# A change to a kernel

A Trainium2 kernel in Tile. Each change is traced through the code before it is run; then its result is given, and at the end why.

## The inputs

From the reference program:

~~~python
D_MODEL = 1024
BATCH = 1
SEQ = 512
DEPTH = 1
DEC_BATCH = 8
DEC_SEQ = 4
PAST_LEN = 4096
PAGE_SIZE = 128
LRU_WIDTH = D_MODEL // 2
LRU_HEADS = 8
LRU_HEAD_DIM = LRU_WIDTH // LRU_HEADS
LRU_CONV = 4
LRU_C = 8.0
SC_WIDTH = D_MODEL // 2
SC_CONV = 3
SSM_WIDTH = D_MODEL // 2
SSM_GROUP = 16
SSM_GROUPS = SSM_WIDTH // SSM_GROUP
SSM_STATE = 64
N_BRANCH = 3
D_FF = 4 * D_MODEL
N_IN = 2 * LRU_WIDTH + 3 * SC_WIDTH + SSM_WIDTH + N_BRANCH * D_MODEL
SPLITS = [LRU_WIDTH, 2 * LRU_WIDTH, 2 * LRU_WIDTH + SC_WIDTH, 2 * LRU_WIDTH + 2 * SC_WIDTH,
          2 * LRU_WIDTH + 3 * SC_WIDTH, 2 * LRU_WIDTH + 3 * SC_WIDTH + SSM_WIDTH]
ALPHA = (2 * DEPTH) ** 0.25
BETA = (8 * DEPTH) ** -0.25
LN_EPS = 1e-5
kernel_name = "hybrid_rglru_shortconv_s5_step"
F32 = jnp.float32
_first_inputs = setup_inputs
_narrow_inputs = setup_inputs
~~~

The reference program's inputs, by name, type and shape:

~~~text
x_prompt: float32 [1, 512, 1024]
x_sample: float32 [8, 4, 1024]
state_lru_conv: float32 [1, 8, 3, 512]
state_lru_h: float32 [1, 8, 512]
state_sconv: float32 [1, 8, 2, 512]
state_ssm_re: float32 [1, 8, 32, 64]
state_ssm_im: float32 [1, 8, 32, 64]
w_in: float32 [1, 1024, 6144]
conv_a_w: float32 [1, 4, 512]
conv_a_b: float32 [1, 512]
gate_x_w: float32 [1, 8, 64, 64]
gate_x_b: float32 [1, 512]
gate_a_w: float32 [1, 8, 64, 64]
gate_a_b: float32 [1, 512]
lru_lambda: float32 [1, 512]
conv_b_w: float32 [1, 3, 512]
ssm_a_re: float32 [1, 32, 64]
ssm_a_im: float32 [1, 32, 64]
ssm_log_dt: float32 [1, 32, 64]
ssm_b_re: float32 [1, 32, 64, 16]
ssm_b_im: float32 [1, 32, 64, 16]
ssm_c_re: float32 [1, 32, 16, 64]
ssm_c_im: float32 [1, 32, 16, 64]
ssm_d: float32 [1, 512]
glu_w: float32 [1, 512, 512]
glu_b: float32 [1, 512]
proj_a: float32 [1, 512, 1024]
proj_b: float32 [1, 512, 1024]
proj_c: float32 [1, 512, 1024]
w_out: float32 [1, 1024, 1024]
ln1_g: float32 [1, 1024]
ln1_b: float32 [1, 1024]
mlp_up: float32 [1, 1024, 4096]
mlp_down: float32 [1, 4096, 1024]
ln2_g: float32 [1, 1024]
ln2_b: float32 [1, 1024]
~~~

## The kernel

This version passes the check below. Parts that the changes do not touch are left out, as marked.

~~~python
import math
from contextlib import ExitStack
import numpy as np
import concourse.bass as bass
import concourse.tile as tile
from concourse import mybir
from concourse._compat import with_exitstack
from concourse.masks import make_identity
F32 = mybir.dt.float32
F32R = mybir.dt.float32r
I32 = mybir.dt.int32
AF = mybir.ActivationFunctionType
ALU = mybir.AluOpType
MUL, ADD, SUB = ALU.mult, ALU.add, ALU.subtract
D = 1024
NB, NS = 8, 4
TS = NB * NS
TP = 512
T = TS + TP
H2 = T // 2
HA = TS + TP // 2
HB = TP // 2
KT = D // 128
NCH = T // 4
ALPHA = 2.0 ** 0.25
EPS = 1e-5
MAGIC = 12582912.0
DFF = 4096
NG = DFF // 512
RAHEAD = 2
W2 = 1
AH1 = 4
CP = {}
# ... lines 34 to 39 left out
NCP = _o
ST = {"lc": 0, "lh": 108, "sc": 144, "sr": 216, "si": 360}
NST = 504
def z_blocks():
    us = [20, 21, 22, 23]
    xy = [b for c in range(4) for b in (c, 4 + c)]
    sb = [8, 9, 10, 11]
    cs = [b for c in range(4) for b in (12 + c, 16 + c)]
    return us, xy, sb, cs
@with_exitstack
def kernel_body(ctx: ExitStack, tc: tile.TileContext, I, O):
    nc = tc.nc
    V, S, G, PE = nc.vector, nc.scalar, nc.gpsimd, nc.tensor
    const = ctx.enter_context(tc.tile_pool(name="const", bufs=1))
    slot = ctx.enter_context(tc.tile_pool(name="slot", bufs=14))
    rawp = ctx.enter_context(tc.tile_pool(name="rawp", bufs=3))
    wp = ctx.enter_context(tc.tile_pool(name="wp", bufs=4))
    tp_ = ctx.enter_context(tc.tile_pool(name="tmp", bufs=4))
    small = ctx.enter_context(tc.tile_pool(name="small", bufs=6))
    psb = ctx.enter_context(tc.tile_pool(name="psb", bufs=4, space=bass.MemoryType.PSUM))
    ph1 = ExitStack()
    s1 = ph1.enter_context(tc.tile_pool(name="s1", bufs=1))
    s2 = ph1.enter_context(tc.tile_pool(name="s2", bufs=2))
    def stile(dt=F32, shape=(128, 4, T), name="s"):
        return slot.tile(list(shape), dt, tag="s", name=name)
    def ttile(n=T, name="t"):
        return tp_.tile([128, n], F32, tag="t", name=name)
    def big():
        return psb.tile([128, 2, 512], F32, tag="big", name="big")
    def flat(ps):
        return ps[:, :, 0:H2]
    def two(ap):
        return ap.rearrange("p (h n) -> p h n", h=2)
    NSUB = I["w"].shape[0]
    wst = {"raw": 0, "sub": 0, "r": {}, "hl": {}, "wp2": None, "cnt": -1, "ahead": 2}
    def w_load(i):
        r = rawp.tile([128, 1024], F32, tag="raw", name="raw")
        nc.sync.dma_start(out=r, in_=I["w"][i])
        wst["r"][i] = r
    def w_raw(i):
        while wst["raw"] <= min(i + RAHEAD, NSUB - 1):
            w_load(wst["raw"])
            wst["raw"] += 1
    def w_split(i):
        w_raw(i)
        r = wst["r"].pop(i)
        pool = wp
        if wst["wp2"] is not None:
            wst["cnt"] += 1
            if wst["cnt"] % (4 + W2) >= 4:
                pool = wst["wp2"]
        h = pool.tile([128, 1024], F32R, tag="wh", name="wh")
        l = pool.tile([128, 1024], F32R, tag="wl", name="wl")
        S.copy(h, r)
        V.tensor_tensor(l, r, h.bitcast(F32), op=SUB)
        wst["hl"][i] = (h, l)
    def wget(i, ahead=None):
        ahead = wst["ahead"] if ahead is None else ahead
        while wst["sub"] <= min(i + ahead, NSUB - 1):
            w_split(wst["sub"])
            wst["sub"] += 1
        return wst["hl"].pop(i)
    cur = [0]
    def wnext(ahead=None):
        r = wget(cur[0], ahead)
        cur[0] += 1
        return r
    def mm3(pairs, first, last, wh, wl, xh, xl):
        for oi, (w, x) in enumerate(((wh, xh), (wh, xl), (wl, xh))):
            for out, a, b in pairs:
                PE.matmul(out, w, x[:, a:b], start=first and oi == 0, stop=last and oi == 2)
    HALVES = ((0, H2), (H2, T))
    PHALVES = ((0, HA), (HA, T))
    def outs_flat(ps):
        return [(ps[:, h, 0:H2], h * H2, (h + 1) * H2) for h in range(2)]
    def outs_p(ps):
        return [(ps[:, 0, 0:HA], 0, HA), (ps[:, 1, TS:HA], HA, T)]
    warm = const.tile([128, 1], F32, name="warm")
    V.memset(warm, 0.0)
    S.activation(warm, warm, AF.Tanh)
    xr = [stile(name="xraw") for _ in range(2)]
    xh = [stile(F32R, name="xh") for _ in range(2)]
    xl = [stile(F32R, name="xl") for _ in range(2)]
    cp = const.tile([128, NCP], F32, name="cp")
    gw = const.tile([128, 2, 4, 128], F32, name="gw")
    def C(n, a=0, b=None):
        o, w = CP[n]
        return cp[:, o + a:o + (w if b is None else b)]
    st = const.tile([128, NST], F32, name="st")
    st_lc = st[:, 0:108].rearrange("p (c b k) -> p c b k", c=4, b=9)
# ... lines 130 to 133 left out
    UW = 384
    wu = {}
    for q in range(4):
        r = rawp.tile([128, 1024], F32, tag="raw", name="raw")
        if q == 0:
            for e in range(2):
                nc.sync.dma_start(out=xr[0][:, e], in_=I["xT"][:, e])
                nc.sync.dma_start(out=r[:, e * UW:(e + 1) * UW], in_=I["w"][q, :, e * UW:(e + 1) * UW])
        else:
            nc.sync.dma_start(out=xr[q // 2][:, 2 * (q % 2):2 * (q % 2) + 2], in_=I["xT"][:, 2 * q:2 * q + 2])
            nc.sync.dma_start(out=r[:, 0:2 * UW], in_=I["w"][q, :, 0:2 * UW])
        h = wp.tile([128, 1024], F32R, tag="wh", name="wh")
        l = wp.tile([128, 1024], F32R, tag="wl", name="wl")
        for e in range(2):
            k = 2 * q + e
            xv, xhv, xlv = (t[k // 4][:, k % 4] for t in (xr, xh, xl))
            ws = slice(e * UW, (e + 1) * UW)
            S.copy(xhv, xv)
            V.tensor_copy(h[:, ws], r[:, ws])
            V.tensor_tensor(l[:, ws], r[:, ws], h[:, ws].bitcast(F32), op=SUB)
            V.tensor_tensor(xlv, xv, xhv.bitcast(F32), op=SUB)
        wu[q] = (h, l)
    wst["raw"] = wst["sub"] = cur[0] = 4
    nc.sync.dma_start(out=cp, in_=I["cp"])
    nc.sync.dma_start(out=gw, in_=I["gw"])
    ident = const.tile([128, 128], F32, name="ident")
    make_identity(nc, ident)
    def X(k):
        return xh[k // 4][:, k % 4], xl[k // 4][:, k % 4]
    U = stile(shape=(128, 16, NCH), name="U")
    us_t = stile(shape=(128, 4, 4, NCH), name="us_t")
    def us_evac(ct, ps):
        for h in range(2):
            src = ps[:, h, 0:H2].rearrange("p (n s) -> p s n", s=4)
            dst = us_t[:, ct, :, h * (NCH // 2):(h + 1) * (NCH // 2)]
            (S.copy if h else V.tensor_copy)(dst, src)
    ups = [big() for _ in range(3)]
    for q in range(4):
        h, l = wu[q]
        for k2 in range(2):
            k = 2 * q + k2
            a, b = X(k)
            for ct in range(3):
                sl = slice(k2 * UW + ct * 128, k2 * UW + ct * 128 + 128)
                mm3(outs_flat(ups[ct]), k == 0, k == KT - 1, h[:, sl], l[:, sl], a, b)
    for ct in range(3):
        us_evac(ct, ups[ct])
    def tt(e, o, a, b, op):
        e.tensor_tensor(o, a, b, op=op)
    def ts(e, o, a, s0, s1_, op0, op1=None):
        if op1 is None:
            e.tensor_scalar(o, a, s0, None, op0=op0)
        else:
            e.tensor_scalar(o, a, s0, s1_, op0=op0, op1=op1)
    def ptile(n, name, dt=F32):
        return const.tile([128, n], dt, name=name)
    scr = {"o": 0}
    def stemp(n):
        o = scr["o"]
        scr["o"] += n
        return scr["t"][:, o:o + n]
    def precise_exp(dst, v, n, name):
        k = stemp(n)
        r = stemp(n)
        ii = ptile(n, name + "i", I32)
        ts(V, r, v, -87.0, 88.0, ALU.max, ALU.min)
        ts(V, k, r, 1.4426950408889634, MAGIC, MUL, ADD)
        ts(V, k, k, MAGIC, None, SUB)
        V.scalar_tensor_tensor(r, k, -0.693359375, r, op0=MUL, op1=ADD)
        V.scalar_tensor_tensor(r, k, 2.12194440e-4, r, op0=MUL, op1=ADD)
        cs = [1.0 / math.factorial(i) for i in range(8)]
        ts(V, dst, r, cs[7], cs[6], MUL, ADD)
        for c in cs[5::-1]:
            tt(V, dst, dst, r, MUL)
            ts(V, dst, dst, c, None, ADD)
        ts(V, ii, k, 127.0, 8388608.0, ADD, MUL)
        tt(V, dst, dst, ii.bitcast(F32), MUL)
    P = {}
    def params():
        scr["t"] = stile(shape=(128, 2176), name="scr")
        ev = stemp(20)
        ex = stemp(20)
        V.tensor_copy(ev[:, 0:16], C("ldt"))
        V.scalar_tensor_tensor(ev[:, 16:20], C("lam"), -1.0, C("lam"), op0=MUL, op1=ALU.min)
        precise_exp(ex, ev, 20, "e0")
        step, e = ex[:, 0:16], ex[:, 16:20]
# ... lines 220 to 232 left out
        V.scalar_tensor_tensor(sp, sp, 2.0, sq, op0=MUL, op1=ADD)
# ... lines 234 to 251 left out
        ts(V, kk, angf, 2.0 / math.pi, MAGIC, MUL, ADD)
        ts(V, kk, kk, MAGIC, None, SUB)
        c1 = float(np.float32(int(math.pi / 2 * 2048) / 2048.0))
        c2_ = math.pi / 2 - c1
# ... lines 256 to 261 left out
        sn = const.tile([128, 8, 16], F32, name="sn")
        cn = const.tile([128, 8, 16], F32, name="cn")
# ... lines 264 to 292 left out
        A_r = const.tile([128, 16, 4], F32, name="A_r")
        A_i = const.tile([128, 16, 4], F32, name="A_i")
        F_r = const.tile([128, 16, 4], F32, name="F_r")
        F_i = const.tile([128, 16, 4], F32, name="F_i")
        u1, u2 = stemp(16), stemp(16)
        def cmul(orr, oi, ar, ai, br, bi):
            tt(V, u1, ar, br, MUL)
            tt(V, u2, ai, bi, MUL)
            tt(V, orr, u1, u2, SUB)
            tt(V, u1, ar, bi, MUL)
            tt(V, u2, ai, br, MUL)
            tt(V, oi, u1, u2, ADD)
# ... lines 305 to 351 left out
    Y = stile(shape=(128, 16, NCH), name="Y")
    zc = stile(shape=(128, 4, 4, NCH), name="zc")
    SU = {}
    ssr = const.tile([128, 16, NB], F32, name="ssr")
    ssi = const.tile([128, 16, NB], F32, name="ssi")
    def ssm_pre(u):
        j0 = 2 * u
        bc = s1.tile([128, 2, 4, 32], F32, tag="bc", name="bc", bufs=2)
        nc.sync.dma_start(out=bc, in_=I["bc"][:, j0:j0 + 2])
        wt = s1.tile([128, 2, 2, 4, 32], F32, tag="wt", name="wt")
        oo = s2.tile([128, 2, 2, 4, 32], F32, tag="oo", name="oo")
        t1 = s1.tile([128, 2, 4, 32], F32, tag="xc", name="sp1")
        t2 = s1.tile([128, 2, 4, 32], F32, tag="xd", name="sp2")
        nci = s2.tile([128, 2, 32], F32, tag="nci", name="nci")
        sh = [128, 2, 4, 32]
        def cb(x):
            return x[:, j0:j0 + 2].unsqueeze(3).to_broadcast(sh)
        def bb(i):
            return bc[:, :, i].unsqueeze(2).to_broadcast(sh)
# ... lines 371 to 386 left out
    def ssm_a(u):
        q = SU[u]
        wt, bc, nci = q["wt"], q["bc"], q["nci"]
        pb = big()
# ... lines 391 to 395 left out
        W = s1.tile([128, 2, 2, 128], F32, tag="W", name="W")
# ... lines 397 to 401 left out
        M = s1.tile([128, 2, 128], F32, tag="M", name="M")
# ... lines 403 to 414 left out
    def ssm_b(u):
        q = SU[u]
        W = q["W"]
        j0 = 2 * u
        sps = []
        pb = big()
# ... lines 421 to 427 left out
        sr, si = sps[0][:, :, NB:], sps[1][:, :, NB:]
        er, ei = P["E_r"][:, j0:j0 + 2], P["E_i"][:, j0:j0 + 2]
        X_ = s1.tile([128, 2, 2, 128], F32, tag="X", name="X")
        a = s1.tile([128, 2, 128], F32, tag="xa", name="xa")
        b = s1.tile([128, 2, 128], F32, tag="xb", name="xb")
        c = s1.tile([128, 2, 128], F32, tag="xc", name="xc")
        d = s1.tile([128, 2, 128], F32, tag="xd", name="xd")
# ... lines 435 to 444 left out
        HP = s2.tile([128, 2, 2, 137], F32, tag="HP", name="HP")
# ... lines 446 to 457 left out
    def ssm_c(u):
        q = SU.pop(u)
        M, oo, HP = q["M"], q["oo"], q["HP"]
        b = big()
        y = b[:, 0, 0:2 * NCH].rearrange("p (j n) -> p j n", j=2)
        for j in range(2):
            PE.matmul(y[:, j], M[:, j], U[:, 2 * u + j], start=True, stop=False)
            PE.matmul(y[:, j], oo[:, 0, j].rearrange("p s c -> p (s c)"), HP[:, 0, j, 0:NCH], start=False, stop=False)
            PE.matmul(y[:, j], oo[:, 1, j].rearrange("p s c -> p (s c)"), HP[:, 1, j, 0:NCH], start=False, stop=True)
        S.activation(Y[:, 2 * u:2 * u + 2], y, AF.Gelu_apprx_tanh)
    def z_move(jj):
        for s in range(4):
            nc.sync.dma_start(out=zc[32 * jj:32 * jj + 32, :, s], in_=Y[32 * s:32 * s + 32, jj:16:4])
    def ssm_state():
# ... lines 472 to 475 left out
        a = s1.tile([128, 16, NB], F32, tag="xa", name="fa")
        b = s1.tile([128, 16, NB], F32, tag="xb", name="fb")
# ... lines 478 to 485 left out
    def z_tile(outs):
        h, l = wnext()
        for k in range(KT):
            a, b = X(k)
            sl = slice(k * 128, k * 128 + 128)
            mm3(outs, k == 0, k == KT - 1, h[:, sl], l[:, sl], a, b)
    ps = big()
# ... lines 493 to 495 left out
    def u_move(jj):
        for sx in range(4):
            nc.sync.dma_start(out=U[32 * sx:32 * sx + 32, jj:16:4], in_=us_t[32 * jj:32 * jj + 32, :, sx])
    SL, SH_, SSC = C("slc"), C("slh"), C("ssc")
# ... lines 500 to 503 left out
    def a_conv(ct, ps):
# ... lines 505 to 512 left out
        def w(k):
            return C("caw", 4 * k + ct, 4 * k + ct + 1)
        acc = ttile(568, "cacc")
        V.tensor_scalar(acc, xp[:, 0:568], w(0), C("cab", ct, ct + 1), op0=MUL, op1=ADD)
        for k in (1, 2):
            V.scalar_tensor_tensor(acc, xp[:, k:568 + k], w(k), acc, op0=MUL, op1=ADD)
        xc = ttile(T, "xc")
        V.scalar_tensor_tensor(xc[:, 0:TS].rearrange("p (b s) -> p b s", b=NB), xs[:, :, 3:7], w(3),
                               acc[:, 0:56].rearrange("p (b k) -> p b k", b=NB)[:, :, 0:4], op0=MUL, op1=ADD)
        V.scalar_tensor_tensor(xc[:, TS:T], xp[:, 59:571], w(3), acc[:, 56:568], op0=MUL, op1=ADD)
        xcs[ct] = xc
    def a_gate(ct):
        xc = xcs.pop(ct)
        hb, c2 = P["hb"], P["c2"]
        tx = ttile(T, "tx")
        for g in range(2):
            ps = big()
            for o, a, b in outs_flat(ps):
                PE.matmul(o, gw[:, g, ct], xc[:, a:b], start=True, stop=True)
            if g == 0:
                S.activation(two(tx), flat(ps), AF.Tanh, bias=hb[:, ct:ct + 1], scale=0.5)
                V.scalar_tensor_tensor(bx[:, ct], tx, 1.0, xc, op0=ADD, op1=MUL)
            else:
                ta = ttile(T, "ta")
                S.activation(two(ta), flat(ps), AF.Tanh, bias=hb[:, 4 + ct:5 + ct], scale=0.5)
                S.activation(aT[:, ct], ta, AF.Tanh, bias=c2[:, ct:ct + 1], scale=c2[:, ct:ct + 1])
    AQ = {}
    def a_sqrt():
        AQ["q"] = stile(name="q")
        S.activation(AQ["q"], aT, AF.Sqrt, scale=-1.0)
    def a_coef(ct):
        r = ttile(T, "r")
        ts(G, r, aT[:, ct], -1.0, 1.0, MUL, ADD)
        V.reciprocal(r, r)
        ts(G, aT[:, ct], r, 2.0, -1.0, MUL, ADD)
        tt(V, r, r, AQ["q"][:, ct], MUL)
        tt(V, bx[:, ct], bx[:, ct], r, MUL)
    def a_scan():
        tm = s1.tile([128, 4, NB], F32, tag="tm", name="tm")
        prev = C("slh").rearrange("p (c b) -> p c b", c=4)
        for s in range(4):
            tt(V, tm, aT[:, :, s:TS:4], prev, MUL)
            prev = bx[:, :, s:TS:4]
            tt(V, prev, tm, prev, ADD)
        S.copy(st_lh[:, :, 0:NB], prev)
        for ct in range(4):
            V.tensor_tensor_scan(bx[:, ct, TS:T], aT[:, ct, TS:T], bx[:, ct, TS:T], 0.0, op0=MUL, op1=ADD)
        S.copy(st_lh[:, :, NB:NB + 1], bx[:, :, T - 1:T])
        AQ["ah"], AQ["al"] = stile(F32R, name="ah"), stile(F32R, name="al")
    def a_out(ct):
        ah, al = AQ["ah"], AQ["al"]
        tt(V, gy[:, ct], gy[:, ct], bx[:, ct], MUL)
        S.copy(ah[:, ct], gy[:, ct])
        tt(V, al[:, ct], gy[:, ct], ah[:, ct].bitcast(F32), SUB)
    side = {}
    def at(i, f, *a):
        side.setdefault(i, []).append((f, a))
    def run_side(i):
        for f, a in side.pop(i, []):
            f(*a)
    U0 = 13
# ... lines 574 to 590 left out
    for ct in range(4):
        ps = big()
        z_tile(outs_p(ps))
        a_conv(ct, ps)
        run_side(ti)
        ti += 1
        ps = big()
        z_tile(outs_flat(ps))
        S.activation(two(gy[:, ct]), flat(ps), AF.Gelu_apprx_tanh)
        run_side(ti)
        ti += 1
    sbt = stile(name="sbt")
    for ct in range(4):
        ps = big()
        z_tile(outs_flat(ps))
        S.copy(two(sbt[:, ct]), flat(ps))
        run_side(ti)
        ti += 1
    bh, bl = stile(F32R, name="bh"), stile(F32R, name="bl")
    for ct in range(4):
        ps = big()
        z_tile(outs_p(ps))
        sc = ttile(T, "sc")
        S.copy(sc[:, 0:TS], ps[:, 0, 0:TS])
        S.copy(two(sc[:, TS:T]), ps[:, :, TS:HA])
        run_side(ti)
        ti += 1
        ps = big()
        z_tile(outs_p(ps))
        up = ttile(562, "up")
        us_ = up[:, 0:48].rearrange("p (b k) -> p b k", b=NB)
        V.tensor_copy(us_[:, :, 0:2], SSC[:, 16 * ct:16 * ct + 16].rearrange("p (b k) -> p b k", b=NB))
        V.memset(up[:, 48:50], 0.0)
        tt(V, us_[:, :, 2:6], ps[:, 0, 0:TS].rearrange("p (b s) -> p b s", b=NB),
           sc[:, 0:TS].rearrange("p (b s) -> p b s", b=NB), MUL)
        tt(V, two(up[:, 50:562]), ps[:, :, TS:HA], two(sc[:, TS:T]), MUL)
        S.copy(st_sc[:, ct, 0:NB], us_[:, :, 4:6])
        S.copy(st_sc[:, ct, NB], up[:, 560:562])
        def w(k):
            return C("cbw", 4 * k + ct, 4 * k + ct + 1)
        acc = ttile(560, "bacc")
        V.tensor_scalar(acc, up[:, 0:560], w(0), None, op0=MUL)
        V.scalar_tensor_tensor(acc, up[:, 1:561], w(1), acc, op0=MUL, op1=ADD)
        vv = ttile(T, "vv")
        V.scalar_tensor_tensor(vv[:, 0:TS].rearrange("p (b s) -> p b s", b=NB), us_[:, :, 2:6], w(2),
                               acc[:, 0:48].rearrange("p (b k) -> p b k", b=NB)[:, :, 0:4], op0=MUL, op1=ADD)
        V.scalar_tensor_tensor(vv[:, TS:T], up[:, 50:562], w(2), acc[:, 48:560], op0=MUL, op1=ADD)
        tt(V, vv, vv, sbt[:, ct], MUL)
        S.copy(bh[:, ct], vv)
        tt(V, bl[:, ct], vv, bh[:, ct].bitcast(F32), SUB)
        run_side(ti)
        ti += 1
    m = [stile(name="m") for _ in range(2)]
    def k4(ps_outs, W, c, kh, kl):
        h, l = W
        for k in range(4):
            sl = slice(k * 256 + c * 128, k * 256 + c * 128 + 128)
            mm3(ps_outs, k == 0, k == 3, h[:, sl], l[:, sl], kh[:, k], kl[:, k])
    def merge(kh, kl, first, out=None):
        nonlocal ti
        W = None
        for mt in range(8):
            g = big()
            z_tile(outs_flat(g))
            if mt % 2 == 0:
                W = wnext()
            p = big()
            k4(outs_flat(p), W, mt % 2, kh, kl)
            th = ttile(T, "th")
            S.activation(two(th), flat(g), AF.Tanh, scale=0.5)
            dst = m[mt // 4][:, mt % 4]
            if first:
                V.scalar_tensor_tensor(two(dst), two(th), 1.0, flat(p), op0=ADD, op1=MUL)
            else:
                V.scalar_tensor_tensor(two(th), two(th), 1.0, flat(p), op0=ADD, op1=MUL)
                tt(G if out is None else V, dst, dst, th, ADD)
            if out is not None:
                hd, ld = (t[mt // 4][:, mt % 4] for t in out)
                S.mul(hd, dst, 0.5)
                V.scalar_tensor_tensor(ld, dst, 0.5, hd.bitcast(F32), op0=MUL, op1=SUB)
            run_side(ti)
            ti += 1
    merge(bh, bl, True)
    merge(AQ["ah"], AQ["al"], False)
    for i in sorted(side):
        run_side(i)
    ph1.close()
    wst["wp2"] = ctx.enter_context(tc.tile_pool(name="wp2", bufs=W2))
    wst["ahead"] = 2 + W2
    zf = zc.rearrange("p c s n -> p c (s n)")
    zh, zl = stile(F32R, name="zh"), stile(F32R, name="zl")
    for ct in range(4):
        S.copy(zh[:, ct], zf[:, ct])
        tt(V, zl[:, ct], zf[:, ct], zh[:, ct].bitcast(F32), SUB)
    ch, cl = stile(F32R, name="ch"), stile(F32R, name="cl")
    W = None
    for ct in range(4):
        if ct % 2 == 0:
            W = wnext()
        ps = big()
        k4(outs_flat(ps), W, ct % 2, zh, zl)
        th = ttile(T, "th")
        S.activation(two(th), flat(ps), AF.Tanh, bias=P["hb"][:, 8 + ct:9 + ct], scale=0.5)
        V.scalar_tensor_tensor(th, th, 1.0, zf[:, ct], op0=ADD, op1=MUL)
        tv = th.rearrange("p (s n) -> p n s", s=4)
        cv, dv = (t[:, ct].rearrange("p (n s) -> p n s", s=4) for t in (ch, cl))
        S.mul(cv, tv, 0.5)
        V.scalar_tensor_tensor(dv, tv, 0.5, cv.bitcast(F32), op0=MUL, op1=SUB)
    mh = [stile(F32R, name="mh") for _ in range(2)]
    ml = [stile(F32R, name="ml") for _ in range(2)]
    merge(ch, cl, False, (mh, ml))
    nc.sync.dma_start(out=O["st"], in_=st)
    x1 = [stile(name="x1") for _ in range(2)]
    for a in range(2):
        nc.sync.dma_start(out=x1[a][:, :, 0:HA], in_=I["xT"][:, 4 * a:4 * a + 4, 0:HA])
    xtok = stile(shape=(128, 2, 1024), name="xtok")
    nc.sync.dma_start(out=xtok, in_=I["xB"].rearrange("(t p) d -> p t d", t=2))
    x1h = [stile(F32R, name="x1h") for _ in range(2)]
    x1l = [stile(F32R, name="x1l") for _ in range(2)]
    def pair_ap(t, mp, a, b):
        return t[mp // 2][:, 2 * (mp % 2):2 * (mp % 2) + 2, a:b]
    TOK = ((0, 32), (32, 160), (160, 288), (288, 416), (416, 544))
    L = {}
    epst = const.tile([128, 1], F32, name="epst")
    V.memset(epst, EPS)
    l1g = const.tile([128, 8], F32, name="l1g")
    ts(V, l1g, C("l1g"), -0.5, None, MUL)
    def ln_T(t):
        c0, c1 = TOK[t]
        n = c1 - c0
        tp = big()
        for ft in range(8):
            o = 128 * (ft % 4)
            PE.transpose(tp[0:n, ft // 4, o:o + 128], x1[ft // 4][:, ft % 4, c0:c1], ident)
        bs = small.tile([128, 2, 6], F32, tag="bs", name="bs")
        for h in range(2):
            V.bn_stats(bs[0:n, h], tp[0:n, h])
        L[t] = [n, tp, bs]
    def ln_rstd(n, bs):
        mv = small.tile([128, 2], F32, tag="mv", name="mv")
        V.bn_aggr(mv[0:n], bs[0:n])
        rs = small.tile([128, 4], F32, tag="rs", name="rs")
        v, y, q, nm = (rs[0:n, i:i + 1] for i in range(4))
        mu = mv[0:n, 0:1]
        S.activation(y, mv[0:n, 1:2], AF.Sqrt, bias=epst[0:n])
        ts(V, v, mv[0:n, 1:2], EPS, None, ADD)
        V.reciprocal(y, y)
        V.scalar_tensor_tensor(q, y, v, y, op0=MUL, op1=MUL)
        V.scalar_tensor_tensor(y, q, 3.0, y, op0=SUB, op1=MUL)
        return mu, y, nm
    def ln1_N(t):
        n, tp, bs = L[t]
        mu, y, nm = ln_rstd(n, bs)
        V.scalar_tensor_tensor(nm, mu, -1.0, y, op0=MUL, op1=MUL)
        xn = stile(shape=(128, 2, 512), name="xn")
        S.activation(xn[0:n], tp[0:n], AF.Identity, bias=nm, scale=y)
        L[t] = [n, xn]
    def ln1_B(t):
        n, xn = L.pop(t)
        c0, c1 = TOK[t]
        tq = big()
        for ft in range(8):
            o = 128 * (ft % 4)
            PE.transpose(tq[:, ft // 4, o:o + n], xn[0:n, ft // 4, o:o + 128], ident[0:n, 0:n])
        for ft in range(8):
            o = 128 * (ft % 4)
            dst, src = x1[ft // 4][:, ft % 4, c0:c1], tq[:, ft // 4, o:o + n]
            if ft % 2:
                S.activation(dst, src, AF.Identity, bias=C("l1b", ft, ft + 1), scale=l1g[:, ft:ft + 1])
            else:
                V.tensor_scalar(dst, src, l1g[:, ft:ft + 1], C("l1b", ft, ft + 1), op0=MUL, op1=ADD)
        for a in range(2):
            S.copy(x1h[a][:, :, c0:c1], x1[a][:, :, c0:c1])
            tt(G, x1l[a][:, :, c0:c1], x1[a][:, :, c0:c1], x1h[a][:, :, c0:c1].bitcast(F32), SUB)
    def kmm(outs, W, nk, kw, c, xs, k0, K):
        h, l = W
        for k in range(nk):
            sl = slice(k * kw + c, k * kw + c + 128)
            kk = k0 + k
            mm3(outs, kk == 0, kk == K - 1, h[:, sl], l[:, sl], xs[0][kk // 4][:, kk % 4], xs[1][kk // 4][:, kk % 4])
    def tokmm(out, W, xs, k0, K, c0, first):
        h, l = W
        for k in range(2):
            kk = k0 + k
            xa, xb = (x[kk // 4][:, kk % 4, c0:c0 + 128] for x in xs)
            sl = slice(512 * k, 512 * k + 512)
            for oi, (x, w) in enumerate(((xa, h), (xa, l), (xb, h))):
                PE.matmul(out, x, w[:, sl], start=first and kk == 0 and oi == 0, stop=kk == K - 1 and oi == 2)
    def wo_A():
        for mp in range(4):
            ps = big()
            for e in range(2):
                kmm([(ps[:, e, 0:HA], 0, HA)], wnext(), KT, 128, 0, (mh, ml), 0, KT)
            r = pair_ap(x1, mp, 0, HA)
            V.scalar_tensor_tensor(r, r, ALPHA, ps[:, :, 0:HA], op0=MUL, op1=ADD)
    bsB = [small.tile([128, 2, 6], F32, tag="bs", name="bs") for _ in range(2)]
    wob = {}
    def wo_B(i):
        c, q = divmod(i, 4)
        if q == 0:
            wob[c] = big()
        W = wnext()
        for t in range(2):
            tokmm(wob[c][:, t], W, (mh, ml), 2 * q, KT, HA + 128 * t, True)
        if q == 3:
            for t in range(2):
                r = xtok[:, t, 512 * c:512 * c + 512]
                V.scalar_tensor_tensor(r, r, ALPHA, wob[c][:, t], op0=MUL, op1=ADD)
                V.bn_stats(bsB[t][:, c], r)
            if c == 1:
                for t in range(2):
                    L[3 + t] = [128, xtok[:, t].rearrange("p (h n) -> p h n", h=2), bsB[t]]
    wo_A()
    wst["ahead"] = AH1
    sides = {0: [(ln_T, 0), (ln1_N, 0), (ln_T, 1), (ln1_N, 1)], 1: [(ln_T, 2), (ln1_N, 2)], 2: [(ln1_B, 0)],
             3: [(ln1_B, 1)], 4: [(ln1_B, 2)]}
    for i in range(8):
        wo_B(i)
        for f, a in sides.get(i, []):
            f(a)
    gb = stile(shape=(128, 2, 1024), name="gb")
    nc.sync.dma_start(out=gb, in_=I["ln2"].partition_broadcast(128))
    ts(G, gb[:, 0], gb[:, 0], -0.5, None, MUL)
    fs = {}
    def up_tile(g, f, lo, hi):
        if g not in fs:
            fs[g] = ([stile(F32R, name="fh")], [stile(F32R, name="fl")])
        fh, fl = fs[g][0][0], fs[g][1][0]
        ps = big()
        t = ttile(T, "rl")
        tv = t[:, 0:hi - lo]
        if hi - lo == T:
            kmm(outs_flat(ps), wnext(), KT, 128, 0, (x1h, x1l), 0, KT)
            S.activation(two(tv), flat(ps), AF.Relu)
        else:
            kmm([(ps[:, 0, 0:hi - lo], lo, hi)], wnext(), KT, 128, 0, (x1h, x1l), 0, KT)
            S.activation(tv, ps[:, 0, 0:hi - lo], AF.Relu)
        tt(V, tv, tv, tv, MUL)
        S.copy(fh[:, f, lo:hi], tv)
        tt(V, fl[:, f, lo:hi], tv, fh[:, f, lo:hi].bitcast(F32), SUB)
    def down(g):
        for mp in range(4):
            W = wnext()
            for e in range(2):
                ps = big()
                kmm(outs_flat(ps), W, 4, 256, 128 * e, fs[g], 0, 4)
                dst = two(x1[mp // 2][:, 2 * (mp % 2) + e])
                V.scalar_tensor_tensor(dst, dst, ALPHA if g == 0 else 1.0, flat(ps), op0=MUL, op1=ADD)
        fs.pop(g)
    sides = {0: [(ln1_N, 3), (ln1_N, 4)], 3: [(ln1_B, 3)], 4: [(ln1_B, 4)]}
    for i in range(8):
        up_tile(i // 4, i % 4, 0, HA)
        for f, a in sides.get(i, []):
            f(a)
    wst["ahead"] = 2 + W2
    for i in range(8):
        up_tile(i // 4, i % 4, HA, T)
    for g in range(2, NG):
        down(g - 2)
        for f in range(4):
            up_tile(g, f, 0, T)
    def downh(Ws, g, a, b, ln=()):
        n = b - a
        for mp in range(4):
            ps = big()
            for e in range(2):
                kmm([(ps[:, e, 0:n], a, b)], Ws[mp], 4, 256, 128 * e, fs[g], 0, 4)
            r = pair_ap(x1, mp, a, b)
            V.tensor_tensor(r, r, ps[:, :, 0:n], op=ADD)
            if mp < len(ln):
                ln_T(ln[mp])
                ln2_N(ln[mp])
    def ln2_N(t):
        n, *tp, bs = L.pop(t)
        if len(tp) == 1:
            tp = (tp[0][0:n, 0], tp[0][0:n, 1]) if t == 0 else tp[0]
        c0, c1 = TOK[t]
        mu, y, nm = ln_rstd(n, bs)
        if t in (1, 2):
            V.scalar_tensor_tensor(nm, mu, -1.0, y, op0=MUL, op1=MUL)
        yo = stile(shape=(128, 2, 512), name="yo")
        if t in (1, 2):
            S.activation(yo[0:n], tp[0:n], AF.Identity, bias=nm, scale=y)
            tt(G, yo[0:n], yo[0:n], gb[0:n, 0].rearrange("p (h n) -> p h n", h=2), MUL)
            tt(G, yo[0:n], yo[0:n], gb[0:n, 1].rearrange("p (h n) -> p h n", h=2), ADD)
            nc.gpsimd.dma_start(out=O["y"][c0:c1], in_=yo[0:n].rearrange("p h n -> p (h n)"))
        else:
            for h in range(2):
                v = yo[0:n, h]
                V.scalar_tensor_tensor(v, tp[h], mu, gb[0:n, 0, 512 * h:512 * h + 512], op0=SUB, op1=MUL)
                V.scalar_tensor_tensor(v, v, y, gb[0:n, 1, 512 * h:512 * h + 512], op0=MUL, op1=ADD)
                nc.sync.dma_start(out=O["y"][c0:c1, 512 * h:512 * h + 512], in_=v)
    def wslot():
        i = cur[0]
        cur[0] += 1
        assert wst["sub"] == i
        w_raw(i)
        wst["sub"] += 1
        r = wst["r"].pop(i)
        t = stile(F32R, shape=(128, 2, 1024), name="w7")
        S.copy(t[:, 0], r)
        V.tensor_tensor(t[:, 1], r, t[:, 0].bitcast(F32), op=SUB)
        return t[:, 0], t[:, 1]
    def toklast(out, c, c0):
        for e in range(2):
            h, l = W7[2 * c + e]
            for k in range(4):
                xa, xb = (x[0][:, k, c0:c0 + 128] for x in fs[g7])
                sl = slice(256 * k, 256 * k + 256)
                for oi, (x, w) in enumerate(((xa, h), (xa, l), (xb, h))):
                    PE.matmul(out[:, 256 * e:256 * e + 256], x, w[:, sl], start=False, stop=e == 1 and k == 3 and oi == 2)
    g6, g7 = NG - 2, NG - 1
    W6 = [wnext(0) for _ in range(4)]
    downh(W6, g6, 0, HA)
    W7 = [wslot() for _ in range(4)]
    downh(W7, g7, 0, HA)
    downh(W6, g6, HA, T, (1, 2, 0))
    for t in (3, 4):
        c0, c1 = TOK[t]
        ps = [big() for _ in range(2)]
        bs = small.tile([128, 2, 6], F32, tag="bs", name="bs")
        for c in range(2):
            for ft in range(4):
                PE.matmul(ps[c][:, 0, 128 * ft:128 * ft + 128], x1[c][:, ft, c0:c1], ident, start=ft == 0, stop=False)
            toklast(ps[c][:, 0], c, c0)
            V.bn_stats(bs[:, c], ps[c][:, 0])
        L[t] = [128, ps[0][:, 0], ps[1][:, 0], bs]
        ln2_N(t)
def _layout(i):
    f = np.float32
    def A(n):
        return np.asarray(i[n], dtype=f)
    x = np.concatenate([A("x_sample").reshape(TS, D), A("x_prompt").reshape(TP, D)], axis=0)
    xT = x.T.reshape(KT, 128, T).transpose(1, 0, 2)
    w_in = A("w_in")[0]
    def k8(w, cols):
        return w[:, cols].reshape(8, 128, -1).transpose(1, 0, 2).reshape(128, -1)
    def blk(w, b):
        return k8(w, slice(128 * b, 128 * b + 128))
    def k4(w, c):
        return w[:, 256 * c:256 * c + 256].reshape(4, 128, 256).transpose(1, 0, 2).reshape(128, 1024)
    us, xy, sb, cs = z_blocks()
    subs = []
    u3 = w_in[:, 128 * us[0]:128 * us[0] + 384].reshape(4, 2, 128, 384).transpose(0, 2, 1, 3).reshape(4, 128, 768)
    for q in range(4):
        subs.append(np.concatenate([u3[q], np.zeros((128, 256), f)], axis=1))
    subs.append(blk(w_in, us[3]))
    for b in xy + sb + cs:
        subs.append(blk(w_in, b))
    pj = {"a": A("proj_a")[0], "b": A("proj_b")[0], "c": A("proj_c")[0]}
    def merge(base, p):
        for mt in range(8):
            subs.append(blk(w_in, base + mt))
            if mt % 2 == 0:
                subs.append(k4(p, mt // 2))
    merge(32, pj["b"])
    merge(24, pj["a"])
    glu = A("glu_w")[0]
    for c in range(2):
        subs.append(k4(glu, c))
    merge(40, pj["c"])
    wo = A("w_out")[0]
    for b in range(8):
        subs.append(blk(wo, b))
    for c in range(2):
        for q in range(4):
            t = wo[256 * q:256 * q + 256, 512 * c:512 * c + 512]
            subs.append(t.reshape(2, 128, 512).transpose(1, 0, 2).reshape(128, 1024))
    mu, md = A("mlp_up")[0], A("mlp_down")[0]
    def ups(g):
        for b in range(4):
            subs.append(blk(mu, 4 * g + b))
    def downs(g):
        for c in range(4):
            subs.append(k4(md[512 * g:512 * g + 512], c))
    for _ in range(2):
        ups(0)
        ups(1)
    for g in range(2, NG):
        downs(g - 2)
        ups(g)
    downs(NG - 2)
    downs(NG - 1)
    w = np.stack(subs)
    def fm(v):
        return v.reshape(-1, 128).T
    def gp(v):
        return v.reshape(16, 128).T
    cols = {
        "caw": np.concatenate([fm(A("conv_a_w")[0, k]) for k in range(4)], axis=1),
        "cab": fm(A("conv_a_b")[0]), "gxb": fm(A("gate_x_b")[0]), "gab": fm(A("gate_a_b")[0]),
        "lam": fm(A("lru_lambda")[0]),
        "cbw": np.concatenate([fm(A("conv_b_w")[0, k]) for k in range(3)], axis=1),
        "glb": fm(A("glu_b")[0]), "l1g": fm(A("ln1_g")[0]), "l1b": fm(A("ln1_b")[0]),
        "slc": A("state_lru_conv")[0].reshape(NB, 3, 4, 128).transpose(3, 2, 0, 1).reshape(128, 96),
        "slh": A("state_lru_h")[0].reshape(NB, 4, 128).transpose(2, 1, 0).reshape(128, 32),
        "ssc": A("state_sconv")[0].reshape(NB, 2, 4, 128).transpose(3, 2, 0, 1).reshape(128, 64),
        "are": gp(A("ssm_a_re")[0]), "aim": gp(A("ssm_a_im")[0]), "ldt": gp(A("ssm_log_dt")[0]),
        "d": np.tile(A("ssm_d")[0].reshape(16, 32).T, (4, 1)),
        "h0r": A("state_ssm_re")[0].reshape(NB, 16, 128).transpose(2, 1, 0).reshape(128, 128),
        "h0i": A("state_ssm_im")[0].reshape(NB, 16, 128).transpose(2, 1, 0).reshape(128, 128),
    }
    cp = np.concatenate([cols[n] for n in CP], axis=1)
    gw = np.zeros((2, 4, 2, 64, 2, 64), f)
    for g, n in enumerate(("gate_x_w", "gate_a_w")):
        a = A(n)[0].reshape(4, 2, 64, 64)
        for e in range(2):
            gw[g, :, e, :, e, :] = a[:, e]
    gw = gw.reshape(2, 4, 128, 128).transpose(2, 0, 1, 3)
    bc = np.zeros((2, 64, 16, 4, 2, 16), f)
    for q, (n, tr) in enumerate((("ssm_b_re", 0), ("ssm_b_im", 0), ("ssm_c_re", 1), ("ssm_c_im", 1))):
        a = A(n)[0]
        if tr:
# ... lines 1004 to 1007 left out
    bc = bc.reshape(128, 16, 4, 32)
    ln2 = np.stack([A("ln2_g")[0], A("ln2_b")[0]])
    d = {"xT": xT, "xB": x[HA:], "w": w, "cp": cp, "gw": gw, "bc": bc, "ln2": ln2}
    return {k: np.ascontiguousarray(v) for k, v in d.items()}
def _unlayout(y, st):
    lc = st[:, 0:108].reshape(128, 4, 9, 3).transpose(2, 3, 1, 0).reshape(9, 3, 512)
    lh = st[:, 108:144].reshape(128, 4, 9).transpose(2, 1, 0).reshape(9, 512)
    sc = st[:, 144:216].reshape(128, 4, 9, 2).transpose(2, 3, 1, 0).reshape(9, 2, 512)
    sr = st[:, 216:360].reshape(128, 16, 9).transpose(2, 1, 0).reshape(9, 32, 64)
    si = st[:, 360:504].reshape(128, 16, 9).transpose(2, 1, 0).reshape(9, 32, 64)
    ys, yp = y[:TS].reshape(NB, NS, D), y[TS:].reshape(1, TP, D)
    states = (lc, lh, sc, sr, si)
    return (yp, ys) + tuple(np.ascontiguousarray(s[8:9][None]) for s in states) + \
        tuple(np.ascontiguousarray(s[0:8][None]) for s in states)
def kernel(**inputs):
    import concourse.bacc as _bacc
    from concourse.bass_utils import run_bass_kernel_spmd as _run
    nc = _bacc.Bacc("TRN2", target_bir_lowering=False, num_devices=1)
    lay = _layout(inputs)
    arrays = {f"in_{k}_dram": v for k, v in lay.items()}
    I = {k: nc.dram_tensor(f"in_{k}_dram", v.shape, F32, kind="ExternalInput").ap() for k, v in lay.items()}
    O = {
        "y": nc.dram_tensor("out_0_dram", (T, D), F32, kind="ExternalOutput").ap(),
        "st": nc.dram_tensor("out_1_dram", (128, NST), F32, kind="ExternalOutput").ap(),
# ... lines 1032 to 1034 left out
    r = _run(nc, [arrays], core_ids=[0])
    return _unlayout(np.asarray(r.results[0]["out_0_dram"]), np.asarray(r.results[0]["out_1_dram"]))
~~~

## The check

Each version is built for the chip and then run in the instruction-level simulator with its race detector on. The run must end, and the outputs must be finite and agree with the reference within bounds. A version can fail by a data race, a semaphore race, a deadlock, NaN or inf, wrong values, a read of memory that it has not written, or a refusal by the build. The simulator fills memory that was never written with NaN and refuses most reads of bytes that still belong to an earlier tile. Tile gives a tile its slot at its first write; tiles of one tag take their slots in the order in which the code first writes them, while other ready work may be reordered; a deadlock over slots is found when the kernel is built.

## Change 1, to the kernel above

~~~diff
--- before.py
+++ after.py
@@ -71,7 +71,7 @@
     def two(ap):
         return ap.rearrange("p (h n) -> p h n", h=2)
     NSUB = I["w"].shape[0]
-    wst = {"raw": 0, "sub": 0, "r": {}, "hl": {}, "wp2": None, "cnt": -1, "ahead": 2}
+    wst = {"raw": 0, "sub": 0, "r": {}, "hl": {}, "wp2": None, "cnt": -1, "ahead": 2, "lim": NSUB}
     def w_load(i):
         r = rawp.tile([128, 1024], F32, tag="raw", name="raw")
         nc.sync.dma_start(out=r, in_=I["w"][i])
@@ -83,6 +83,11 @@
     def w_split(i):
         w_raw(i)
         r = wst["r"].pop(i)
+        h, l = wtile()
+        S.copy(h, r)
+        V.tensor_tensor(l, r, h.bitcast(F32), op=SUB)
+        wst["hl"][i] = (h, l)
+    def wtile():
         pool = wp
         if wst["wp2"] is not None:
             wst["cnt"] += 1
@@ -90,12 +95,10 @@
                 pool = wst["wp2"]
         h = pool.tile([128, 1024], F32R, tag="wh", name="wh")
         l = pool.tile([128, 1024], F32R, tag="wl", name="wl")
-        S.copy(h, r)
-        V.tensor_tensor(l, r, h.bitcast(F32), op=SUB)
-        wst["hl"][i] = (h, l)
+        return h, l
     def wget(i, ahead=None):
         ahead = wst["ahead"] if ahead is None else ahead
-        while wst["sub"] <= min(i + ahead, NSUB - 1):
+        while wst["sub"] <= min(i + ahead, wst["lim"] - 1):
             w_split(wst["sub"])
             wst["sub"] += 1
         return wst["hl"].pop(i)
@@ -675,6 +678,8 @@
     for i in sorted(side):
         run_side(i)
     ph1.close()
+    srp = ctx.enter_context(tc.tile_pool(name="srp", bufs=1))
+    upp = ctx.enter_context(tc.tile_pool(name="upp", bufs=1))
     wst["wp2"] = ctx.enter_context(tc.tile_pool(name="wp2", bufs=W2))
     wst["ahead"] = 2 + W2
     zf = zc.rearrange("p c s n -> p c (s n)")
@@ -808,9 +813,6 @@
         wo_B(i)
         for f, a in sides.get(i, []):
             f(a)
-    gb = stile(shape=(128, 2, 1024), name="gb")
-    nc.sync.dma_start(out=gb, in_=I["ln2"].partition_broadcast(128))
-    ts(G, gb[:, 0], gb[:, 0], -0.5, None, MUL)
     fs = {}
     def up_tile(g, f, lo, hi):
         if g not in fs:
@@ -828,27 +830,143 @@
         tt(V, tv, tv, tv, MUL)
         S.copy(fh[:, f, lo:hi], tv)
         tt(V, fl[:, f, lo:hi], tv, fh[:, f, lo:hi].bitcast(F32), SUB)
-    def down(g):
-        for mp in range(4):
-            W = wnext()
-            for e in range(2):
-                ps = big()
-                kmm(outs_flat(ps), W, 4, 256, 128 * e, fs[g], 0, 4)
-                dst = two(x1[mp // 2][:, 2 * (mp % 2) + e])
-                V.scalar_tensor_tensor(dst, dst, ALPHA if g == 0 else 1.0, flat(ps), op0=MUL, op1=ADD)
-        fs.pop(g)
     sides = {0: [(ln1_N, 3), (ln1_N, 4)], 3: [(ln1_B, 3)], 4: [(ln1_B, 4)]}
     for i in range(8):
         up_tile(i // 4, i % 4, 0, HA)
         for f, a in sides.get(i, []):
             f(a)
-    wst["ahead"] = 2 + W2
+    wst["lim"] = cur[0] + 8
     for i in range(8):
         up_tile(i // 4, i % 4, HA, T)
+    X1 = [[t[i] for t in (x1h, x1l)] for i in range(2)]
+    N1, N2 = slice(0, H2), slice(H2, T)
+    Tt = [stile(F32R, shape=(128, 2, 4, H2), name="Tt") for _ in range(4)]
+    def t_make():
+        sr = srp.tile([128, 2, 4, H2], F32, tag="sr", name="sr")
+        u, v = sr[:, 0], sr[:, 1]
+        def put(i, t):
+            S.copy(Tt[i][:, 0], t)
+            V.tensor_tensor(Tt[i][:, 1], t, Tt[i][:, 0].bitcast(F32), op=SUB)
+        tt(V, u, x1[0][:, :, N2], x1[0][:, :, N1], SUB)
+        put(0, u)
+        tt(V, v, x1[1][:, :, N2], u, SUB)
+        put(1, v)
+        tt(V, u, x1[1][:, :, N2], x1[0][:, :, N2], SUB)
+        put(2, u)
+        tt(V, v, x1[1][:, :, N1], v, SUB)
+        put(3, v)
+    def B(i, n):
+        return [x[:, :, n] for x in X1[i]]
+    def Tx(i):
+        return [Tt[i][:, 0], Tt[i][:, 1]]
+    wq = {"prep": [], "n": 0, "live": 0, "t": []}
+    def pump():
+        while wq["live"] < 4 + W2 and wq["n"] < len(wq["prep"]):
+            wq["t"].append(wq["prep"][wq["n"]]())
+            wq["n"] += 1
+            wq["live"] += 1
+    def take():
+        pump()
+        return wq["t"].pop(0)
+    def done():
+        wq["live"] -= 1
+        pump()
+    def raw(i, j):
+        w_raw(j)
+        return wst["r"][i]
+    def split(src, n=1024):
+        h, l = wtile()
+        S.copy(h[:, 0:n], src)
+        V.tensor_tensor(l[:, 0:n], src, h[:, 0:n].bitcast(F32), op=SUB)
+        return h, l
+    def add_plain(i):
+        wq["prep"].append(lambda: split(raw(i, i)))
+    def add_pair(i):
+        sd = {}
+        def p_s():
+            a, b = raw(i, i), raw(i + 1, i)
+            sr = srp.tile([128, 2048], F32, tag="sr", name="sr")
+            A11, A12, A21, A22 = a[:, 0:512], a[:, 512:], b[:, 0:512], b[:, 512:]
+            S1, S2, S3, S4 = (sr[:, 512 * q:512 * q + 512] for q in range(4))
+            tt(G, S1, A21, A22, ADD)
+            tt(G, S2, S1, A11, SUB)
+            tt(G, S3, A11, A21, SUB)
+            tt(G, S4, A12, S2, SUB)
+            sd["s"] = sr
+            return split(sr[:, 0:1024])
+        wq["prep"] += [lambda: split(raw(i, i)), p_s, lambda: split(sd["s"][:, 1024:]),
+                       lambda: split(raw(i + 1, i)[:, 512:], 512)]
+    def prod(out, W, o, x):
+        h, l = W
+        for k in range(4):
+            sl = slice(o + 128 * k, o + 128 * k + 128)
+            for oi, (w, y) in enumerate(((h, x[0]), (h, x[1]), (l, x[0]))):
+                PE.matmul(out, w[:, sl], y[:, k], start=k == 0 and oi == 0, stop=k == 3 and oi == 2)
+    def up_pair(g, q):
+        if g not in fs:
+            fs[g] = ([stile(F32R, name="fh")], [stile(F32R, name="fl")])
+        fh, fl = fs[g][0][0], fs[g][1][0]
+        t = [ttile(T, "rl") for _ in range(2)]
+        uu = upp.tile([128, 4, H2], F32, tag="uu", name="uu")
+        p1, u2, u3, u4 = (uu[:, i] for i in range(4))
+        def mk():
+            p = big()
+            return p[:, 0, 0:H2], p[:, 1, 0:H2]
+        P1, P5 = mk()
+        Wa = take()
+        prod(P1, Wa, 0, B(0, N1))
+        S.copy(p1, P1)
+        Ws = take()
+        prod(P5, Ws, 0, Tx(0))
+        P6, P7 = mk()
+        prod(P6, Ws, 512, Tx(1))
+        done()
+        tt(V, u2, P6, p1, ADD)
+        tt(V, u4, P5, u2, ADD)
+        Wt = take()
+        prod(P7, Wt, 0, Tx(2))
+        tt(V, u3, P7, u2, ADD)
+        tt(V, t[1][:, N2], P7, u4, ADD)
+        P4, P2 = mk()
+        Wz = take()
+        prod(P4, Wz, 0, Tx(3))
+        done()
+        tt(V, t[1][:, N1], P4, u3, ADD)
+        prod(P2, Wa, 512, B(1, N1))
+        done()
+        tt(V, t[0][:, N1], P2, p1, ADD)
+        P3, _ = mk()
+        prod(P3, Wt, 512, B(1, N2))
+        done()
+        tt(V, t[0][:, N2], P3, u4, ADD)
+        for e in range(2):
+            f, v = 2 * q + e, t[e]
+            S.activation(v, v, AF.Relu)
+            S.activation(v, v, AF.Square)
+            S.copy(fh[:, f], v)
+            tt(V, fl[:, f], v, fh[:, f].bitcast(F32), SUB)
+    def down_mp(g, mp, W):
+        for e in range(2):
+            ps = big()
+            kmm(outs_flat(ps), W, 4, 256, 128 * e, fs[g], 0, 4)
+            dst = two(x1[mp // 2][:, 2 * (mp % 2) + e])
+            V.scalar_tensor_tensor(dst, dst, ALPHA if g == 0 else 1.0, flat(ps), op0=MUL, op1=ADD)
+    t_make()
+    base = cur[0]
     for g in range(2, NG):
-        down(g - 2)
-        for f in range(4):
-            up_tile(g, f, 0, T)
+        for q in range(2):
+            add_plain(base)
+            add_plain(base + 1)
+            add_pair(base + 2)
+            base += 4
+    for g in range(2, NG):
+        for q in range(2):
+            for mp in (2 * q, 2 * q + 1):
+                down_mp(g - 2, mp, take())
+                done()
+            up_pair(g, q)
+        fs.pop(g - 2)
+    cur[0] = base
     def downh(Ws, g, a, b, ln=()):
         n = b - a
         for mp in range(4):
@@ -899,6 +1017,11 @@
                 sl = slice(256 * k, 256 * k + 256)
                 for oi, (x, w) in enumerate(((xa, h), (xa, l), (xb, h))):
                     PE.matmul(out[:, 256 * e:256 * e + 256], x, w[:, sl], start=False, stop=e == 1 and k == 3 and oi == 2)
+    wst["sub"] = cur[0]
+    wst["lim"] = NSUB
+    gb = stile(shape=(128, 2, 1024), name="gb")
+    nc.sync.dma_start(out=gb, in_=I["ln2"].partition_broadcast(128))
+    ts(G, gb[:, 0], gb[:, 0], -0.5, None, MUL)
     g6, g7 = NG - 2, NG - 1
     W6 = [wnext(0) for _ in range(4)]
     downh(W6, g6, 0, HA)
@@ -967,8 +1090,11 @@
         ups(0)
         ups(1)
     for g in range(2, NG):
-        downs(g - 2)
-        ups(g)
+        for q in range(2):
+            for c in (2 * q, 2 * q + 1):
+                subs.append(k4(md[512 * (g - 2):512 * (g - 1)], c))
+            for b in (2 * q, 2 * q + 1):
+                subs.append(blk(mu, 4 * g + b))
     downs(NG - 2)
     downs(NG - 1)
     w = np.stack(subs)
~~~

### Trace

1. Hunks in order.
 - `wst` gains `"lim"`. `w_split` is divided into `wtile()` (tags `wh`/`wl`, pools `wp`/`wp2`) and the two split instructions. `wget` stops at `lim`.
 - New pools `srp` and `upp`, one buffer each, open after `ph1.close()`.
 - `gb` moves from before the up phase to just before `W6`.
 - `down` is removed. `wst["ahead"]` stays at `AH1`=4 for the second set of eight up tiles, and `lim` is `cur[0]+8`.
 - New code: `t_make`, the `wq` weight queue, `prod`, `up_pair`, `down_mp`. These use slot tag `s` (four `Tt`, plus `fh`/`fl`), tag `t`, and PSUM tag `big`.
 - `_layout` interleaves two down subs with two up subs.

2. Algebra. `blk` stores k-tile k at columns 128k, so `a[:, 0:512]` is A11 (first output block, first K half) and `a[:, 512:]` is A12; `b` holds A21 and A22. `p_s` makes S1=A21+A22, S2=S1-A11, S3=A11-A21, S4=A12-S2. `t_make` gives T1=B12-B11, T2=B22-T1, T3=B22-B12, and last `tt(V, v, x1[1][:, :, N1], v, SUB)` = B21-T2, which is the negative of Winograd's T4.

3. Products. `Wa` at 0 with B11 is P1, and at 512 with B21 is P2. `Ws` gives P5=S1·T1 and P6=S2·T2. `Wt` gives P7=S3·T3 and, at 512, P3=S4·B22. `Wz` gives A22·(B21-T2), the negated P4. Then u2=P1+P6, u4=u2+P5, u3=u2+P7; C11=P1+P2, C12=u4+P3, C22=u4+P7, and C21=u3+(negated P4), where the usual form subtracts. All four are correct, and `t[e]` with `f=2q+e` is the right block. The extra rounding of one Winograd level is small against three-term fp32r splits.

4. Does `t_make` read x1 before it is rescaled? It is issued before the first `down_mp`, and the in-place update there is a write after read on tracked tiles. `ln1_B` 3 and 4 run in the first up loop, so x1, x1h and x1l are complete. `u` is rewritten only after `put(0, u)` in program order; the tracker holds it.

5. Weight order. Layout per (g, q): k4 c=2q, 2q+1 of group g-2, then blk 2q, 2q+1 of group g. The queue per (g, q): `add_plain(base)`, `add_plain(base+1)`, `add_pair(base+2)`. They match. 6·2·4=48 subs, the same as 6·8 before, so `cur[0]=base` lands on `downs(NG-2)`.

6. Raw tiles, 3 slots. The last `w_split` before the loop is for lim-1, which loads through lim+1. `add_plain(base)` calls `w_raw(base)`, loading base+2. In `p_s`, `raw(i+1, i)` needs i+1, already loaded because `w_raw(i)` reaches i+2. Tile i+3 is requested only by the next half's plain, after the `Wz` split of i+1 is emitted. At the end `w_raw(base-2)` reached base, so `w_split(base)` finds its entry; `sub=cur[0]` satisfies `assert wst["sub"] == i` after four `wnext(0)`.

7. Queue counts. Six preps and six `done()` per half: two downs, Ws, Wz, Wa, Wt. At most Wa, Wt, Wz are taken at once, and five are live, so `pop(0)` always finds an entry. `sd["s"]` is set by `p_s` before the third lambda, since preps run in order.

8. Can the weight slots lock? `Wa` outlives `Ws`. If Wa sits in `wp2`, the tile five later (the second down weight of the next half) waits for P2. P2 needs Wa and PSUM only, and Wt and Wz are already prepared in `wp`. If Ws held `wp2`, the later `wp` tile waits for Wz or Wa, again released by matmuls emitted from tiles already written. Ready work passes a blocked first write, so there is no cycle. `sr` is freed by the Wt split, five preps before its next user.

9. Slots of tag `s` (14). Before `t_make`: x1 2, x1h/x1l 4, xtok 1, fs0 and fs1 4, xn 2 = 13. After xtok and both xn go: 10, plus Tt 4 = 14, exactly full. `up_pair(2, 0)` then writes a new `fh` while `fs[0]` is still needed by `down_mp(0, 2)` and `(0, 3)`. Is this a deadlock?

10. The blocked instruction is `S.copy(fh[:, f], v)`. What `down_mp(0, 2)` and `(0, 3)` need: weights (from matmuls that never touch fh), `big` slots (evacuated into `uu` and `t`, not fh), and fs0. None has tag `s` or `t`. The two `t` tiles stay held, but `up_pair(2, 1)` has the other two of four, and `uu` is released once the t halves are added. So the two downs are ready work, they release fs0, and fh then fl get its two slots. The wait costs time only. g=3 repeats with fs1, fs2 live, up to g=7 waiting on fs5.

11. After the loop: x1 2, fs6/fs7 4, then gb 1 and W7 4 = 11, leaving room for `yo` as Tt, x1h and x1l drain. This is why `gb` moved; its first reader after the in-place scaling, `ln2_N`, comes later.

12. PSUM. Each `big` is two banks, and each product of 272 fp32 (1088 B) sits in its own bank, so `start` in one never clears the other's bits; the Trainium skill's PSUM page limits the clearing to the written bank. Each V add has one PSUM operand (P6 with p1, P5 with u2, and so on). GpSimd touches only SBUF (`tt(G, S1...)`). The unused half of the P3 tile is never read, and `Wz` writes and reads only columns 0:512.

13. Space. Closed s1: bc 2048, wt 2048, xa–xd 4096, W 2048, M 1024, X 2048, tm 128 = 13440. Closed s2: 2·(2048+256+2192)=8992. Sum 22432 at least. New: 8704+4352+8192=21248. It fits in what was freed.

14. Remaining. With `ahead`=4 five weight tiles are live, equal to 4+W2. `Square` runs in place on ACT after `Relu`; both are filler functions. `Tt` is 2·4·272·4=8704 B, the slot size. `_layout`'s left-out lines concern `bc` only.

15. The riskiest place is step 9's full slot pool. It is closed by `down_mp` depending on no later `s` tile. No wrong operand or index was found, so the forecast is a pass, with the remaining risk a build deadlock.

Verdict before the run: it passes the check (chance of passing: 80 in 100).

### Result

The version passed the check.

## Why change 1 passed

A near version deadlocked:

~~~text
DeadlockException: Deadlock detected!
Tile Tt_6145 (needed by I-6157, InstTensorCopy from kernel.py::851) is waiting for a slot of tag 's' of pool 'slot' (bufs=14); all of that tag's slots are held by Tt_6142, Tt_6143, Tt_6144, fh_5522, fh_5711, fl_5523, fl_5712, gb_5519, x1_4963, x1_4964, x1h_4969, x1h_4970, x1l_4971, x1l_4972.
Tile sr_6177 (needed by I-6178, InstTensorTensor from kernel.py::185) is waiting for a slot of tag 'sr' (without tag= or offset=, a tile's tag is its name) of pool 'srp' (bufs=1); all of that tag's slots are held by sr_6146.
[cut]
~~~

From that version to this one (the hunks that bear on the fault; one other is left out):

~~~diff
--- before.py
+++ after.py
@@ -814,7 +814,4 @@
         for f, a in sides.get(i, []):
             f(a)
-    gb = stile(shape=(128, 2, 1024), name="gb")
-    nc.sync.dma_start(out=gb, in_=I["ln2"].partition_broadcast(128))
-    ts(G, gb[:, 0], gb[:, 0], -0.5, None, MUL)
     fs = {}
     def up_tile(g, f, lo, hi):
@@ -1020,4 +1020,7 @@
     wst["sub"] = cur[0]
     wst["lim"] = NSUB
+    gb = stile(shape=(128, 2, 1024), name="gb")
+    nc.sync.dma_start(out=gb, in_=I["ln2"].partition_broadcast(128))
+    ts(G, gb[:, 0], gb[:, 0], -0.5, None, MUL)
     g6, g7 = NG - 2, NG - 1
     W6 = [wnext(0) for _ in range(4)]
~~~

The tightest place is tag `s`. At `t_make` ten slots stay held (two `x1`, four `x1h`/`x1l`, four for `fs[0]` and `fs[1]`), and the four `Tt` make exactly 14. What keeps this within `bufs=14` is that `gb` is created only after the group loop, beside `wst["lim"] = NSUB`.

The near version created and wrote `gb` before `fs = {}`. Its message lists 14 holders, `gb_5519` among them, and `Tt_6145`, the fourth `Tt`, waiting. After its in-place scaling `gb` is read only in `ln2_N`, at the end of the kernel, so it could not leave. The cycle is likely this: `t_make` keeps `sr_6146` until its last `put`; the second line shows `sr_6177` waiting for that buffer. Without it the Winograd weights cannot be split, and the weights of the remaining group-0 downs come later under the same tags `wh`/`wl`, so `fs[0]` is never freed.

Here the pool is full too, and `fh` of group 2 must wait. That wait resolves: the two remaining downs of group 0 need weights and PSUM, nothing that depends on the new `fh`, so they free two slots.

The deciding rule, slots taken at first write and in code order within a tag, is the stated check; the count is from the code and the message. One hunk between the two versions is not printed; the printed lines of the message name `gb` among the holders, and the printed hunks move `gb`.

On a chip. No chip run of this version is shown, and a pass in the simulator leaves that open.

The trace in hindsight. The forecast was right. Steps 9 to 11 decided it: the count of 10 plus 4 equal to 14, the waiting `fh` whose release needs no later `s` tile, and the reason `gb` moved. Recounted: 13440 plus 8992 is 22432 B, 8704 plus 4352 plus 8192 is 21248 B, 48 weight blocks, six preps and six `done()` per half. One sentence of step 10 is false as written: it lists `fs[0]` among the needs and says that none has tag `s`, but `fs[0]` comes from `stile` and so does `x1`, which these downs update. What holds is that both are already written, so the downs need no new slot of `s` or `t`; the conclusion stands. Step 14 rests partly on a guess: the ScalarE page names relu among the functions in every set and does not name Square there; only speed is at stake. The pass settles the open build deadlock of steps 8 and 10, and the simulated values of steps 2 and 3. The last sentence of step 14 is about left-out lines of `_layout` and is inferred from the `bc` loop around them.

To carry over. When a change adds long-lived tiles to a tag already near `bufs`, count the holders at the new tiles' first writes, including any tile loaded early for a late reader. If the count reaches the limit, check that the work which frees a slot needs nothing that waits behind the blocked tile.
